# A change to a kernel

A Trainium2 kernel in raw Bass. Each change is traced through the code before it is run; then its result is given, and at the end why.

## The inputs

From the reference program:

~~~python
D_MODEL = 1024
BATCH = 1
SEQ = 256
DEPTH = 2
CHUNK = 64
Q_BLOCK = 128
CONV_WIDTH = 1024
CONV_GROUPS = 16
CONV_K = 3
MLA_HEADS = 16
QK_NOPE = 64
QK_ROPE = 32
V_DIM = 64
Q_LORA = 256
KV_LORA = 128
ROPE_THETA = 10000.0
N_BRANCH = 2
D_FF_DENSE = 2816
N_EXPERTS = 8
TOP_K = 2
D_FF_EXPERT = 1792
N_DENSE = (DEPTH + 1) // 2
N_MOE = DEPTH // 2
EPS = 1e-6
IN_SIZES = (CONV_WIDTH, CONV_WIDTH, CONV_WIDTH, Q_LORA, KV_LORA + QK_ROPE, N_BRANCH * D_MODEL)
IN_COLS = sum(IN_SIZES)
kernel_name = "hybrid_shortconv_mla_moe_trunk"
_drawn_inputs = setup_inputs
def setup_inputs(seed: int = 0) -> dict:
    key = jax.random.key(seed)
    ks = jax.random.split(key, 32)
    def nrm(k, shape, fan_in):
        return jax.random.normal(k, shape, jnp.float32) * (fan_in ** -0.5)
    def gain(k, shape):
        return 1.0 + 0.05 * jax.random.normal(k, shape, jnp.float32)
    x = jax.random.normal(ks[0], (BATCH, SEQ, D_MODEL), jnp.float32)
    offset = jax.random.randint(ks[1], (BATCH,), 0, 64, dtype=jnp.int32) * CHUNK
    positions = offset[:, None] + jnp.arange(SEQ, dtype=jnp.int32)[None, :]
    H = MLA_HEADS
    return {
        "x": x,
        "positions": positions,
        "norm_mix": gain(ks[2], (DEPTH, D_MODEL)),
        "w_in": nrm(ks[3], (DEPTH, D_MODEL, IN_COLS), D_MODEL),
        "b_gate": 0.02 * jax.random.normal(ks[4], (DEPTH, N_BRANCH * D_MODEL), jnp.float32),
        "conv_w": nrm(ks[5], (DEPTH, CONV_K, 1, CONV_WIDTH), CONV_K),
        "w_conv_out": nrm(ks[6], (DEPTH, CONV_WIDTH, D_MODEL), CONV_WIDTH),
        "norm_q": gain(ks[7], (DEPTH, Q_LORA)),
        "norm_kv": gain(ks[8], (DEPTH, KV_LORA)),
        "w_uq": nrm(ks[9], (DEPTH, Q_LORA, H * (QK_NOPE + QK_ROPE)), Q_LORA),
        "w_ukv": nrm(ks[10], (DEPTH, KV_LORA, H * (QK_NOPE + V_DIM)), KV_LORA),
        "w_attn_out": nrm(ks[11], (DEPTH, H * V_DIM, D_MODEL), H * V_DIM),
        "w_mix_out": nrm(ks[12], (DEPTH, D_MODEL, D_MODEL), D_MODEL),
        "norm_ffn": gain(ks[13], (DEPTH, D_MODEL)),
        "dense_w_gate": nrm(ks[14], (N_DENSE, D_MODEL, D_FF_DENSE), D_MODEL),
        "dense_w_up": nrm(ks[15], (N_DENSE, D_MODEL, D_FF_DENSE), D_MODEL),
        "dense_w_down": nrm(ks[16], (N_DENSE, D_FF_DENSE, D_MODEL), D_FF_DENSE),
        "router_w": nrm(ks[17], (N_MOE, D_MODEL, N_EXPERTS), D_MODEL),
        "moe_w_gate": nrm(ks[18], (N_MOE, N_EXPERTS, D_MODEL, D_FF_EXPERT), D_MODEL),
        "moe_w_up": nrm(ks[19], (N_MOE, N_EXPERTS, D_MODEL, D_FF_EXPERT), D_MODEL),
        "moe_w_down": nrm(ks[20], (N_MOE, N_EXPERTS, D_FF_EXPERT, D_MODEL), D_FF_EXPERT),
        "norm_final": gain(ks[21], (D_MODEL,)),
    }
def setup_inputs(seed=0):
    import zlib
    import numpy as np
    out = dict(_drawn_inputs(seed))
    spreads = {}
    factors = {'norm_q': 2.828, 'norm_kv': 3.466}
    for name, (base, spread) in spreads.items():
        noise = np.random.default_rng([zlib.crc32(name.encode()), seed]).standard_normal(out[name].shape)
        drawn = base * np.exp(spread * noise) if base else spread * noise
        out[name] = __import__('jax').numpy.asarray(drawn.astype(out[name].dtype))
    for name, factor in factors.items():
        out[name] = (out[name] * factor).astype(out[name].dtype)
    return out
~~~

## The kernel

This version passes the check below. Parts that the changes do not touch are left out, as marked.

~~~python
from contextlib import ExitStack
import concourse.bass as bass
import numpy as np
from concourse import mybir
F32 = mybir.dt.float32
F32R = mybir.dt.float32r
I32 = mybir.dt.int32
U32 = mybir.dt.uint32
ACT = mybir.ActivationFunctionType
ALU = mybir.AluOpType
AX = mybir.AxisListType.X
ds = bass.ds
P = 128
D = 1024
KC = D // P
S = 256
NT = S // P
DEPTH = 2
CHUNK = 64
CONV_K = 3
HEADS, NOPE, ROPE, VD = 16, 64, 32, 64
QK = NOPE + ROPE
RH = ROPE // 2
Q_LORA, KV_LORA = 256, 128
LAT = Q_LORA + KV_LORA + ROPE
LC = (Q_LORA + KV_LORA) // P
F_DENSE, F_EXPERT, EXPERTS = 2816, 1792, 8
EPS = 1e-6
THETA = 10000.0
SCALE = float(QK) ** -0.5
MASKED = -1e30
NB = 512
HB = 256
HC = HB // P
SLOT = 2048
G_CHUNKS = ((0, 3), (3, 3), (6, 2))
COL_B, COL_C, COL_U, COL_LAT, COL_G = 0, D, 2 * D, 3 * D, 3 * D + LAT
BLK_LAT, BLK_CU, BLK_B, BLK_GATE0, BLK_UQ, BLK_UKV, BLK_CONV, BLK_GATE, BLK_CONV1, BLK_ATT, BLK_MIX, MIXER = (
    0, 1, 5, 7, 8, 9, 10, 11, 14, 15, 17, 19)
DENSE = F_DENSE // HB
MIX = (0, MIXER + DENSE)
FFN = (MIXER, 2 * MIXER + DENSE)
SLAB_SIZES = tuple(n * NB for _, n in G_CHUNKS)
LAT_SIZES = tuple(n * LAT for _, n in G_CHUNKS)
UQ_SIZES = (2 * NB,) * 3
UKV_SIZES = (2 * NB, NB, NB)
FFN_SIZES = (SLOT,) * 3
def mixer_sizes(b):
    return {BLK_LAT: LAT_SIZES, BLK_UQ: UQ_SIZES, BLK_UKV: UKV_SIZES, MIXER: FFN_SIZES}.get(b, SLAB_SIZES)
def weight_slot(block, j):
    if isinstance(block, int) and (block >= MIX[1] or (block, j) == (MIX[1] - 1, 2)):
        return (j + 1) % 3
    return j
def free_after(block, j):
    return {(MIX[1] - 1, 2): (0, MIX[1]), (MIX[1], 0): (1, MIX[1]), (MIX[1], 1): (2, MIX[1] - 1)}.get((block, j), (j, block))
def raw_value(block, j, first):
    if j == 2:
        return 16 * (block + 1)
    doubled = {MIX[0]: 0, FFN[0]: 0, MIX[1]: DENSE, FFN[1]: DENSE}[first]
    return 16 * (first + doubled) + (32 if first in FFN else 16) * (block - first + 1)
GRANULE_AHEAD = {6 * g + s: (BLK_GATE + g + 1, j) for g in range(2) for s, j in ((2, 0), (4, 1), (6, 2))}
GRANULE_AHEAD.update({14: (BLK_CONV1, 0), HEADS + 2: (BLK_CONV1, 1)})
PAIR_CU, PAIR_B, PAIR_GATE0, PAIR_UQ, PAIR_UKV, PAIR_CONV, PAIR_GATE, PAIR_CONV1, PAIR_ATT, PAIR_MIX, PAIRS = (
    0, 4, 6, 7, 10, 14, 15, 18, 19, 21, 23)
GATE_BLK = (BLK_GATE0, BLK_GATE, BLK_GATE + 1, BLK_GATE + 2)
GATE_PAIR = (PAIR_GATE0, PAIR_GATE, PAIR_GATE + 1, PAIR_GATE + 2)
GATE_SLOTS = 6
HALF = F_EXPERT // 2
HN, HK = HALF // 2, HALF // P
FIRST_KEY = 4096.0
GU_N = 2 * KC
STEPS = 2 * EXPERTS
ROUNDS = 2
RAW_SLOTS, W_SLOTS, SLOT_W = 12, 6, 1024
GRANULES = [(r, k, n) for r in range(ROUNDS) for k in range(STEPS + 1) for n in range(GU_N + HK)
            if (k < STEPS if n < GU_N else k > 0)]
SEQ = {g: i for i, g in enumerate(GRANULES)}
PER_ROUND = len(GRANULES) // ROUNDS
def granule_width(n):
    return HALF if n < GU_N else D
PAIRS_E = EXPERTS // 2
SMALL = P // 2
def is_small(k):
    return k % 4 >= 2
def small_steps(r, k):
    return 2 * (PAIRS_E * r + k // 4) + k % 4 - 2
SPLITS = []
# ... lines 88 to 93 stand in the diff
BETWEEN = {(STEPS - 1, 22): ("hidden", STEPS - 1, 0)}
for p in range(PAIRS_E):
    k = 4 * p
    BETWEEN[k, 11], BETWEEN[k, 13] = ("gate", p, 0), ("sel", p, 0)
    for q, n in enumerate((3, 9)):
        BETWEEN[k + 1, n], BETWEEN[k + 2, n] = ("hidden", k, q), ("hidden", k + 1, q)
    BETWEEN[k + 3, 5] = ("hidden", k + 2, 0)
    if p:
        BETWEEN[k, 5] = ("hidden", k - 1, 0)
        for q, n in enumerate((1, 5, 7, 11)):
            BETWEEN[k + 2, n] = ("back", p - 1, q)
    if p < PAIRS_E - 1:
        for i, at in enumerate(((2, 13), (2, 15), (3, 1), (3, 3), (3, 7), (3, 9), (3, 11), (3, 13))):
            BETWEEN[k + at[0], at[1]] = (("tokens_hi", "tokens_lo")[i // 4], p + 1, i % 4)
BETWEEN_ORDER = [BETWEEN[at] for at in sorted(BETWEEN)]
TURN = {what: i for i, what in enumerate(BETWEEN_ORDER)}
def build_trunk(nc, x, positions, norm_mix, w_in, b_gate, conv_w, w_conv_out, norm_q, norm_kv, w_uq, w_ukv,
                w_attn_out, w_mix_out, norm_ffn, dense_w_gate, dense_w_up, dense_w_down, router_w,
                moe_w_gate, moe_w_up, moe_w_down, norm_final, out):
    ctx = ExitStack()
    with ctx:
        sizeof = 4
        at = [(nc.sbuf_base + 31) // 32 * 32]
        def place(name, shape, dt=F32):
            t = nc.alloc_sbuf_tensor_at(name, shape, dt, offset=at[0])
            at[0] += (int(np.prod(shape[1:])) * sizeof + 31) // 32 * 32
            return t
        def regions(*groups):
            start, end, got = at[0], at[0], []
            for group in groups:
                at[0] = start
                got += [place(*t) for t in group]
                end = max(end, at[0])
            at[0] = end
            return got
        def sem(name):
            return ctx.enter_context(nc.semaphore(name))
        raw = place("raw", [P, 2, 3, SLOT])
        w_hi = place("w_hi", [P, 3, SLOT], F32R)
        w_lo = place("w_lo", [P, 3, SLOT], F32R)
        h = place("h", [P, NT, D])
        aT_hi, aT_lo, xT0, fold = regions(
            [("aT_hi", [P, KC, S], F32R), ("aT_lo", [P, KC, S], F32R)],
            [("xT0", [P, KC, 3 * P], F32R), ("fold", [P, HALF], F32R)])
        ident = place("ident", [P, P])
        mask = place("mask", [P, 3 * P])
        cos = place("cos", [P, NT, RH])
        sin = place("sin", [P, NT, RH])
        COL_LAT_GAIN, COL_NORM = DEPTH * CONV_K * KC, DEPTH * (CONV_K * KC + LC)
        NCOL = COL_NORM + 2 * DEPTH * KC
        cols = place("cols", [P, NCOL])
        rwt = place("rwt", [P, KC * EXPERTS])
        expert_gate = place("expert_gate", [P, NT, EXPERTS])
        rope_k = place("rope_k", [P, 4, NT, RH])
        k_rope = place("k_rope", [P, NT, ROPE])
        small = place("small", [P, 64])
        sq_sum, var = small[:, 0:2], small[:, 2:4]
        rstd = [small[:, 42 + 2 * N:44 + 2 * N] for N in range(2 * DEPTH + 1)]
        lat_sq, lat_var, lat_rstd = small[:, 6:10], small[:, 10:14], small[:, 14:18]
        minus_half = small[:, 18:22]
        neg_max = small[:, 22:24]
        gain0 = small[:, 52:52 + KC]
        row_sum = small[:, 24:26]
        row_inv = (small[:, 26:28], small[:, 32:34])
        lat_scale = small[:, 28:32]
        mixed, y_hi, y_lo = regions(
            [("mixed", [P, NT, D])],
            [("y_hi", [P, D], F32R), ("y_lo", [P, D], F32R)])
        gates, xn_hi, xn_lo, _, hg = regions(
            [("gates", [P, NT, 2 * D])],
            [("xn_hi", [P, NT, D], F32R), ("xn_lo", [P, NT, D], F32R)],
            [("hg_pad", [P, NT, D]), ("hg", [P, NT, D])])
        xs, lT_hi, lT_lo, y1_hi, y1_lo = regions(
            [("xs", [P, NT, D])],
            [("lT_hi", [P, LC, S], F32R), ("lT_lo", [P, LC, S], F32R)],
            [("y1_hi", [P, D], F32R), ("y1_lo", [P, D], F32R)])
        (proj, zT, q, k, v, sg_buf, hid_buf, hT_hi_buf, hT_lo_buf, rt, gain, sel, selT, slot_no, token_slot, chosen, tri, ones, tri_r, ones_r, counts, flag, iota_i, shift, key, key_base, top, order, rank_of, moved, slot_sorted, gate_sorted, slot_gate, ang, turns, rowc, row0, pos_i, posf, freq) = regions(
            [("proj", [P, 3, NT, D]), ("zT", [P, KC, S])],
            [("q", [P, NT, HEADS * QK]), ("k", [P, NT, HEADS * QK]), ("v", [P, NT, HEADS * VD])],
            [("sg_buf", [P, HALF]), ("hid_buf", [P, HALF]),
             ("hT_hi_buf", [P, HALF], F32R), ("hT_lo_buf", [P, HALF], F32R),
# ... lines 175 to 200 left out
        assert at[0] <= nc.sbuf_usable_end, at[0] - nc.sbuf_usable_end
# ... lines 202 to 233 left out
        e_raw_in = [sem(f"e_raw_in{s}") for s in range(RAW_SLOTS)]
        e_hi_made, e_lo_made, e_used, e_silu_made, e_hid_made, e_hid_tr, e_hT_hi_made, e_hT_lo_made = (sem(n) for n in (
            "e_hi_made", "e_lo_made", "e_used", "e_silu_made", "e_hid_made", "e_hid_tr", "e_hT_hi_made", "e_hT_lo_made"))
# ... lines 237 to 285 left out
        def raw_of(i, n=1):
            at_slot = (i + RAW_SLOTS // 2) % RAW_SLOTS
            return raw_slot[:, at_slot:at_slot + n, 0:granule_width(GRANULES[i][2])]
        def split_of(slots, m):
            i, n = SPLITS[m]
            at_slot = (i + 2) % W_SLOTS
            return slots[:, at_slot:at_slot + n, 0:granule_width(GRANULES[i][2])]
# ... lines 293 to 296 left out
        def w_of(slots, i):
            return slots[:, (i + 2) % W_SLOTS, 0:granule_width(GRANULES[i][2])]
# ... lines 299 to 312 left out
        def second_round(eng, round_of, after=None):
# ... lines 314 to 321 left out
        def _(sp):
            loaded_reg = sp.alloc_register("loaded")
            def load(b, j, first, parts, settled=False):
                at_span_start = isinstance(b, int) and b == first
                before = {FFN[0]: MIX[0], MIX[1]: FFN[0], FFN[1]: MIX[1]}.get(first) if at_span_start else first
                loaded = raw_value(b - 1, j, before) if settled or b >= 1 else None
                if not isinstance(b, int):
                    sp.reg_mov(loaded_reg, loaded)
                    loaded = sp.snap(loaded_reg)
                if settled or b >= 2:
                    sp.wait_ge(lo_made[j], b - 1)
                if settled or b >= 1:
                    sp.wait_ge(raw_in[j], loaded)
                for dst, src in parts:
                    sp.dma_start(dst, src).then_inc(raw_in[j], 16)
            def slot(b, j, n, width):
                return raw[:, b % 2, j, 0:n * width].rearrange("p (c n) -> p c n", n=width)
            def slab(b, first, w, col, width=NB):
                for j, (c0, n) in enumerate(G_CHUNKS):
                    load(b, j, first, [(slot(b, j, n, width), w[:, c0:c0 + n, col:col + width])])
            def chunks(w):
                return w.rearrange("(c p) n -> p c n", p=P)
            def gate_up(b, i, first, w_gate, w_up, settled):
                for j in range(2):
                    dst = raw[:, b % 2, j, :].rearrange("p (c w n) -> p c w n", w=2, n=HB)
                    load(b, j, first, [(dst[:, :, n, :], w[:, 4 * j:4 * j + 4, ds(i * HB, HB)])
                                       for n, w in enumerate((w_gate, w_up))], settled)
            def down(b, i, first, w_down):
                load(b, 2, first, [(slot(b, 2, HC, D), w_down[:, ds(i * HC, HC), :])], True)
            def ffn(F, first, n, w_gate, w_up, w_down):
                gate_up(F, 0, first, w_gate, w_up, True)
                with sp.Fori(1, n) as i:
                    gate_up(F + i, i, first, w_gate, w_up, True)
                    down(F + i - 1, i - 1, first, w_down)
                down(F + n - 1, n - 1, first, w_down)
            sp.dma_start(row0[:, :], norm_mix[0].rearrange("(c p) -> c p", p=P)).then_inc(row0_in, 16)
            def input_half(u):
                part = slice(u * NB, (u + 1) * NB)
                sp.dma_start(h[:, :, part], x[0].rearrange("(t p) d -> p t d", p=P)[:, :, part]).then_inc(h_in[u], 16)
            input_half(0)
            for L in range(DEPTH):
                B = MIX[L]
                w_in_c = chunks(w_in[L])
                if L == 0:
                    for c, j, at_c in FIRST:
                        if c == 2:
                            input_half(1)
                        sp.dma_start(raw[:, 0, j, at_c * LAT:(at_c + 1) * LAT], w_in_c[:, c, COL_LAT:COL_LAT + LAT]).then_inc(
                            raw_in[LAST_OF[c]] if c in LAST_OF else first_in[c], 16)
                else:
                    slab(B + BLK_LAT, B, w_in_c, COL_LAT, LAT)
                for s, col in enumerate((COL_C, COL_C + NB, COL_U, COL_U + NB, COL_B, COL_B + NB)):
                    slab(B + BLK_CU + s, B, w_in_c, col)
                slab(B + BLK_GATE0, B, w_in_c, COL_G)
                for j in range(3):
                    b = B + BLK_UQ
                    load(b, j, B, [(slot(b, j, 2, NB), chunks(w_uq[L])[:, :, j * NB:(j + 1) * NB])])
                for j, (c0, n) in enumerate(((0, 2), (2, 1), (3, 1))):
                    b = B + BLK_UKV
                    load(b, j, B, [(raw[:, b % 2, j, 0:n * NB], w_ukv[L][:, c0 * NB:(c0 + n) * NB])])
                slab(B + BLK_CONV, B, chunks(w_conv_out[L]), 0)
                for g in range(1, 4):
                    slab(B + GATE_BLK[g], B, w_in_c, COL_G + g * NB)
                slab(B + BLK_CONV1, B, chunks(w_conv_out[L]), NB)
                for u in range(2):
                    slab(B + BLK_ATT + u, B, chunks(w_attn_out[L]), u * NB)
                for u in range(2):
                    slab(B + BLK_MIX + u, B, chunks(w_mix_out[L]), u * NB)
                if L == 0:
                    ffn(FFN[0], FFN[0], DENSE, chunks(dense_w_gate[0]), chunks(dense_w_up[0]), chunks(dense_w_down[0]))
                else:
                    def expert_loads(r):
                        experts_at = {}
                        for i in range(PER_ROUND * r, PER_ROUND * (r + 1)):
                            _, k, n = GRANULES[i]
                            if n == 0 and k % 2 == 0:
                                if k == 0:
                                    experts_at[0] = 0
                                else:
                                    if k == 2:
# ... lines 402 to 419 stand in the diff
                sp.wait_ge(xs_made, t + 1)
                sp.dma_start(out[0, t * P:(t + 1) * P, :], xs[:, t, :]).then_inc(stored, 16)
            sp.wait_ge(stored, 16 * NT)
        @block.gpsimd
        def _(pool):
            links = [0]
            def link(ins):
                links[0] += 1
                ins.then_inc(pool_link, 1)
                pool.wait_ge(pool_link, links[0])
            for t in range(NT):
                pool.dma_start(pos_i[:, t:t + 1], positions[0, t * P:(t + 1) * P].rearrange("(p o) -> p o", o=1)).then_inc(pos_in, 16)
            link(pool.memset(ident[:, :], 0.0))
            pool.affine_select(out=ident[:, :], in_=ident[:, :], compare_op=ALU.not_equal, fill=1.0, base=0,
                               pattern=[[-1, P]], channel_multiplier=1).then_inc(ident_made, 1)
            pool.memset(minus_half, -0.5)
            link(pool.memset(mask[:, :], 0.0))
            pool.memset(mask[0:CHUNK, CHUNK:P], MASKED)
            pool.memset(mask[0:CHUNK, 2 * P + CHUNK:3 * P], MASKED)
            pool.memset(lat_scale[:, 0:2], 1.0 / Q_LORA)
            pool.memset(lat_scale[:, 2:4], 1.0 / KV_LORA)
            inv_freq = np.float32(THETA) ** (-np.arange(0, ROPE, 2, dtype=np.float32) / np.float32(ROPE))
            for n in range(RH):
                last = pool.memset(freq[:, n:n + 1], float(inv_freq[n]))
            last.then_inc(consts_made, 1)
            def norm_root(N):
                pool.wait_ge(sq_act, N + 1)
                pool.wait_ge(sq_dve, N + 1)
                link(pool.tensor_scalar(var, sq_sum, 1.0 / D, EPS, ALU.mult, ALU.add))
                pool.tensor_tensor(rstd[N], var, minus_half[:, 0:2], ALU.pow).then_inc(rstd_made, 1)
            norm_root(0)
            pool.dma_start(rwt[:, :].rearrange("p (c e) -> p c e", e=EXPERTS),
                           router_w[0].rearrange("(c p) e -> p c e", p=P)).then_inc(router_in, 16)
            pool.dma_start(gates[:, 0, :], b_gate[0].partition_broadcast(P)).then_inc(bias_in, 16)
            pool.dma_start(gates[:, 1, :], b_gate[0].partition_broadcast(P)).then_inc(bias_in, 16)
            for L in range(DEPTH):
                if L:
                    norm_root(2 * L)
                pool.wait_ge(lat_squared, 4 * (L + 1))
                link(pool.tensor_tensor(lat_var, lat_sq, lat_scale, ALU.mult))
                link(pool.tensor_scalar(lat_var, lat_var, EPS, None, ALU.add))
                link(pool.tensor_tensor(lat_rstd, lat_var, minus_half, ALU.pow))
                pool.wait_ge(rstd_made, 2 * L + 1)
                for n in range(2):
                    pool.tensor_tensor(lat_rstd[:, 2 * n:2 * n + 2], lat_rstd[:, 2 * n:2 * n + 2], rstd[2 * L],
                                       ALU.mult).then_inc(lat_rstd_made, 1)
                pool.wait_ge(o_made, HEADS * (L + 1))
                if L == 1:
                    pool.dma_start(gain[:, :], norm_ffn[1].partition_broadcast(P)).then_inc(gain_in, 16)
                    pool.iota(iota_i[:, :], pattern=[[1, S]], base=1, channel_multiplier=0).then_inc(iota_made, 1)
                    link(pool.memset(ones[:, :], 1.0))
                    pool.affine_select(out=tri[:, :], in_=ones[:, :], compare_op=ALU.is_ge, fill=0.0, base=0,
                                       pattern=[[1, P]], channel_multiplier=-1).then_inc(iota_made, 1)
                norm_root(2 * L + 1)
                if L == 0:
                    pool.wait_ge(m_made, 4)
                    for t in range(NT):
                        pool.dma_start(gates[:, t, :], b_gate[1].partition_broadcast(P)).then_inc(bias_in, 16)
            pool.wait_ge(weighed, 2 * NT)
            pool.wait_ge(gain_in, 16)
            pool.dma_start(gain[:, :], norm_final.partition_broadcast(P)).then_inc(gain_in, 16)
            norm_root(4)
        @block.scalar
        def _(act):
            def hi(b, j, n, first, settled=False):
                act.wait_ge(raw_in[j], raw_value(b, j, first))
                if settled or b >= 1:
                    reader, value = free_after(b, j) if isinstance(b, int) else (j, b)
                    act.wait_ge(used[reader], value)
                act.activation(w_hi[:, weight_slot(b, j), 0:n], raw[:, b % 2, j, 0:n], ACT.Copy).then_inc(hi_made[j], 1)
            def his(L, b):
                first = MIX[L] if b < MIXER else FFN[L]
                for j in range(3 if b < MIXER else 2):
                    hi(MIX[L] + b, j, mixer_sizes(b)[j], first)
            def square_tile(N):
                wait_residual(act, N)
                act.activation(xs[:, 0, :], h[:, 0, :], ACT.Square, accum_out=sq_sum[:, 0:1]).then_inc(sq_act, 1)
            def transposed_hi(use, dst, banks=range(4)):
                for n in banks:
                    act.wait_ge(tr_made, 4 * use + n + 1)
# ... lines 500 to 513 left out
            def mixer(L):
# ... lines 515 to 569 left out
                hi(B + BLK_UQ, 0, UQ_SIZES[0], B)
                for n in range(4):
                    act.wait_ge(prod_made, 4 * L + n + 1)
                    act.activation(bT_hi[:, 2 * n:2 * n + 2, :], acc[:, 2 * n:2 * n + 2, :], ACT.Copy).then_inc(prod_hi, 1)
                for j in (1, 2):
                    hi(B + BLK_UQ, j, UQ_SIZES[j], B)
                act.wait_ge(prod_lo, 4 * (L + 1))
                for j in range(3):
                    hi(B + BLK_UKV, j, UKV_SIZES[j], B)
                    out_copy(L, PAIR_UQ + j, lambda t: q[:, t, j * NB:(j + 1) * NB])
                for c in range(4):
                    wait_out(act, L, PAIR_UKV + c, 1)
                    src = bank[2 * ((PAIR_UKV + c) % 2) + 1][:, :].rearrange("p (h d) -> p h d", d=NOPE + VD)
                    act.activation(k[:, 1, :].rearrange("p (h d) -> p h d", d=QK)[:, 4 * c:4 * c + 4, 0:NOPE],
                                   src[:, :, 0:NOPE], ACT.Copy).then_inc(kv_act, 1)
                    act.activation(v[:, 1, :].rearrange("p (h d) -> p h d", d=VD)[:, 4 * c:4 * c + 4, :],
                                   src[:, :, NOPE:], ACT.Copy).then_inc(act_out[1], 1)
                    if c == 0:
                        hi(B + BLK_CONV, 0, SLAB_SIZES[0], B)
                for j in (1, 2):
                    hi(B + BLK_CONV, j, SLAB_SIZES[j], B)
                his(L, BLK_GATE)
                act.wait_ge(heads_ready, 6 * (L + 1))
                out_copy(L, PAIR_CONV, lambda t: mixed[:, t, 0:NB])
                for n in range(HEADS + 3):
                    if n < HEADS:
                        act.wait_ge(qk_tr, HEADS * L + n + 1)
                        if n:
                            act.wait_ge(s_made, HEADS * L + n)
                        act.activation(qkT[0:QK, :], bank[B_QK][0:QK, :], ACT.Copy).then_inc(qk_in, 1)
                    if 1 <= n <= HEADS:
                        act.wait_ge(max_made, 2 * (HEADS * L + n))
                        if n >= 2:
                            act.wait_ge(p_tr, HEADS * L + n - 1)
                            act.wait_ge(inv_made, HEADS * L + n - 1)
                        act.activation(p_buf[:, 0:P], s_buf[:, 0:P], ACT.Exp, bias=neg_max[:, 0:1],
                                       accum_out=row_sum[:, 0:1]).then_inc(p_made, 1)
                        act.activation(p_buf[:, P:3 * P], s_buf[:, P:3 * P], ACT.Exp, bias=neg_max[:, 1:2],
                                       accum_out=row_sum[:, 1:2]).then_inc(p_made, 1)
                    if 2 <= n <= HEADS + 1:
                        act.wait_ge(p_tr, HEADS * L + n - 1)
                        if n >= 3:
                            act.wait_ge(o_made, HEADS * L + n - 2)
                        act.activation(pT[:, :], bank[B_PT][:, 0:3 * P], ACT.Copy).then_inc(p_in, 1)
                    if n == HEADS + 2:
                        transposed_hi(4 * L + 1, aT_hi, (0, 1))
                    if n in GRANULE_AHEAD:
                        b, j = GRANULE_AHEAD[n]
                        hi(B + b, j, SLAB_SIZES[j], B)
                hi(B + BLK_CONV1, 2, SLAB_SIZES[2], B)
                transposed_hi(4 * L + 1, aT_hi, (2, 3))
                hi(B + BLK_ATT, 0, SLAB_SIZES[0], B)
                for t in range(NT):
                    wait_read(act, L, GATE_PAIR[3], t)
                    act.activation(gates[:, t, :], gates[:, t, :], ACT.Sigmoid).then_inc(gate_made, 1)
                    hi(B + BLK_ATT, t + 1, SLAB_SIZES[t + 1], B)
                his(L, BLK_ATT + 1)
                hi(B + BLK_MIX, 0, SLAB_SIZES[0], B)
                transposed_hi(4 * L + 2, bT_hi, (0, 1))
                for j in (1, 2):
                    hi(B + BLK_MIX, j, SLAB_SIZES[j], B)
                transposed_hi(4 * L + 2, bT_hi, (2, 3))
                his(L, BLK_MIX + 1)
                if L == 0:
                    hi(B + MIXER, 0, SLOT, FFN[0])
                    residual_hi(1, 3, (0,))
                    hi(B + MIXER, 1, SLOT, FFN[0])
                    residual_hi(1, 3, (1,))
                else:
                    expert_hi(0)
                    residual_copies((0, 1))
                    expert_hi(2)
                    square_tile(3)
                    residual_copies((2,))
                    expert_hi(4)
            def residual_copies(banks):
                for n in banks:
                    act.wait_ge(tr_made, 28 + n + 1)
                    act.activation(hT[:, 2 * n:2 * n + 2, :], bank[B_T + n][:, :].rearrange("p (c s) -> p c s", s=S),
                                   ACT.Copy).then_inc(hT_act, 1)
# ... lines 650 to 657 stand in the diff
                        act.wait_ge(e_used, W_BEFORE[i + n - 1] + 1)
                    act.activation(split_of(hi_slot, m), raw_of(i, n), ACT.Copy).then_inc(e_hi_made, 1)
            def silu(F, fb):
                for t in range(NT):
                    act.wait_ge((gu_made, used[1])[t], (fb + 1, F + 1)[t])
                    act.activation(sg[:, t, :], bank[B_GU + t][:, 0:HB], ACT.Silu,
                                   scale=rstd[1][:, t:t + 1]).then_inc(silu_made, 1)
            def hidden_hi(fb, dst=hT_hi):
                act.wait_ge(hid_tr, fb + 1)
                act.activation(dst[:, :, :], bank[B_HT][:, :].rearrange("p (c s) -> p c s", s=S), ACT.Copy).then_inc(hT_hi_made, 1)
            def ffn_step(F, fb, first, ahead):
                hi(F - 1, 2, SLOT, first, True)
                hidden_hi(fb - 1)
                if ahead:
                    hi(F + 1, 0, SLOT, first, True)
                    silu(F, fb)
                    hi(F + 1, 1, SLOT, first, True)
            act.dma_start(rowc[0:COL_LAT_GAIN, :], conv_w.rearrange("l k o (c p) -> (l k o c) p", p=P)).then_inc(rows_in, 16)
            r = COL_LAT_GAIN
            for part in (norm_q, norm_kv, norm_mix, norm_ffn):
                n = DEPTH * part.shape[1] // P
                act.dma_start(rowc[r:r + n, :], part.rearrange("l (c p) -> (l c) p", p=P)).then_inc(rows_in, 16)
                r += n
            act.wait_ge(ident_made, 1)
            act.activation(neg_max[:, 0:1], ident[:, 0:1], ACT.Copy)
            mixer(0)
            square_tile(1)
            F = FFN[0]
            hi(F + 1, 0, SLOT, F, True)
            act.wait_ge(rstd_made, 2)
            silu(F, 0)
            hi(F + 1, 1, SLOT, F, True)
            with act.Fori(1, DENSE - 1) as i:
                ffn_step(F + i, i, F, True)
            ffn_step(F + DENSE - 1, DENSE - 1, F, False)
            hi(F + DENSE - 1, 2, SLOT, F, True)
            silu(F + DENSE - 1, DENSE - 1)
            hi(MIX[1], 0, LAT_SIZES[0], MIX[1])
            hidden_hi(DENSE - 1, hT_last_hi)
            hi(MIX[1], 1, LAT_SIZES[1], MIX[1])
            mixer(1)
            act.wait_ge(rstd_made, 4)
            for t in range(NT):
                act.wait_ge(weighed, 2 + t + 1)
                act.activation(xn_hi[:, t, :], hg[:, t, :], ACT.Copy, scale=rstd[3][:, t:t + 1]).then_inc(xn_hi_made, 1)
            act.wait_ge(lmax_made, 1)
            for t in range(NT):
                act.activation(rt[:, t, 5, 0:1], rt[:, t, 4, 0:1], ACT.Exp, scale=rstd[3][:, t:t + 1]).then_inc(lexp_made, 1)
            def tokens_of(b):
                return bank[b][:, 0:3 * P].rearrange("p (c s) -> p c s", c=2)
            def pair_hi(r, p, q, b):
                act.wait_ge(x_hi_tr, 4 * (PAIRS_E * r + p) + q + 1)
                act.activation(xT[p % 2][:, 2 * q:2 * q + 2, 0:P + SMALL], tokens_of(b), ACT.Copy).then_inc(x_hi_in, 1)
            def pair_lo(r, p, q, b):
                act.wait_ge(x_lo_tr, 4 * (PAIRS_E * r + p) + q + 1)
                dst = xT[p % 2][:, 2 * q:2 * q + 2, :]
                act.activation(dst[:, :, P + SMALL:2 * P], tokens_of(b)[:, :, P:P + SMALL], ACT.Copy)
                act.activation(dst[:, :, 2 * P:3 * P], tokens_of(b)[:, :, 0:P], ACT.Copy).then_inc(x_lo_in, 1)
            def sel_transposed(r, p, b):
                act.wait_ge(selT_tr, PAIRS_E * r + p + 1)
                act.activation(selT[:, p % 2, :, :], bank[b][:, :].rearrange("p (x s) -> p x s", s=S), ACT.Copy).then_inc(selT_in, 1)
            def slot_gates(r, p, b):
                act.wait_ge(gate_tr, PAIRS_E * r + p + 1)
                act.activation(slot_gate[:, p % 2, :], bank[b][:, 0:2], ACT.Copy).then_inc(gate_in, 1)
            def fold_low(r, k, banks, part):
                s = small_steps(r, k)
                act.wait_ge(e_used, SEQ[r, k, (KC, GU_N)[part] - 1] + 1)
                if 2 * s + part:
                    act.wait_ge(e_folded, 2 * s + part)
                for u in range(2):
                    act.activation(fold[:, u * HN:(u + 1) * HN], bank[banks[u]][:, 0:HN], ACT.Copy).then_inc(e_fold_made, 1)
            def expert_silu(r, k, rows):
                if is_small(k):
                    act.wait_ge(e_folded, 2 * small_steps(r, k) + 1)
                else:
                    act.wait_ge(e_used, SEQ[r, k, KC - 1] + 1)
                if r or k:
                    act.wait_ge(e_hid_made, 2 * (STEPS * r + k))
                for u in range(2):
                    act.activation(sg_buf[0:rows, u * HN:(u + 1) * HN], bank[B_GATE[u]][0:rows, 0:HN], ACT.Silu).then_inc(e_silu_made, 1)
            def hidden_hi_half(r, k, q, b):
                act.wait_ge(e_hid_tr, 2 * (STEPS * r + k) + q + 1)
                if is_small(k):
                    act.activation(hT_small[:, :, 0, :], bank[b][:, 0:HK * SMALL].rearrange("p (c s) -> p c s", s=SMALL),
                                   ACT.Copy).then_inc(e_hT_hi_made, 2)
                else:
                    c0, c1 = ((0, 4), (4, HK))[q]
                    act.activation(hT_hi_buf[:, c0 * P:c1 * P], bank[b][:, 0:(c1 - c0) * P], ACT.Copy).then_inc(e_hT_hi_made, 1)
            def output_hi(r, e):
                act.wait_ge(e_used, SEQ[r, 2 * e + 2, GU_N + HK - 1] + 1)
# ... lines 748 to 751 left out
            def experts(r):
# ... lines 753 to 772 left out
                for i in range(PER_ROUND * r, PER_ROUND * (r + 1)):
                    _, k, n = GRANULES[i]
                    if i % 2 and i + W_SLOTS < PER_ROUND * (r + 1):
                        expert_hi(i - 1 + W_SLOTS)
                    if k < STEPS and is_small(k):
# ... lines 778 to 781 left out
                        elif n == GU_N:
# ... lines 783 to 786 left out
                    if n == GU_N + HK - 1 and k % 2 == 0:
# ... lines 788 to 792 left out
        def _(dve):
# ... lines 794 to 860 left out
            def mixer(L):
# ... lines 862 to 949 left out
                for c in range(4):
                    wait_out(dve, L, PAIR_UKV + c, 0)
                    src = heads_of(bank[2 * ((PAIR_UKV + c) % 2)][:, :], NOPE + VD)
                    link(dve.tensor_copy(heads_of(k[:, 0, :], QK)[:, 4 * c:4 * c + 4, 0:NOPE], src[:, :, 0:NOPE]))
                    dve.tensor_copy(heads_of(v[:, 0, :], VD)[:, 4 * c:4 * c + 4, :], src[:, :, NOPE:]).then_inc(dve_out[0], 1)
# ... lines 955 to 1067 left out
            def expert_lo(first):
                for m in sorted({SPLIT_OF[first], SPLIT_OF[first + 1]}):
                    i, n = SPLITS[m]
                    dve.wait_ge(e_hi_made, m + 1)
                    dve.tensor_tensor(split_of(lo_slot, m), raw_of(i, n), split_of(hi_slot, m).bitcast(F32),
                                      ALU.subtract).then_inc(e_lo_made, 1)
# ... lines 1074 to 1137 left out
            def by_rank(dst, src):
                for t in range(NT):
                    last = dve.tensor_tensor(moved[:, t, :, :], rank_of[:, :, :], src[:, t, :].unsqueeze(1).to_broadcast([P, EXPERTS, EXPERTS]),
# ... lines 1141 to 1179 left out
            def expert_hidden(r, k, rows):
                if is_small(k):
                    dve.wait_ge(e_folded, 2 * small_steps(r, k) + 2)
                else:
                    dve.wait_ge(e_used, SEQ[r, k, GU_N - 1] + 1)
# ... lines 1185 to 1189 left out
            def hidden_lo_half(r, k, q, b):
                dve.wait_ge(e_hT_hi_made, 2 * (STEPS * r + k) + q + 1)
                if is_small(k):
                    dve.tensor_tensor(hT_small[:, :, 1, :], bank[b][:, 0:HK * SMALL].rearrange("p (c s) -> p c s", s=SMALL),
                                      hT_small[:, :, 0, :].bitcast(F32), ALU.subtract).then_inc(e_hT_lo_made, 2)
                    return
                c0, c1 = ((0, 4), (4, HK))[q]
                dve.tensor_tensor(hT_lo_buf[:, c0 * P:c1 * P], bank[b][:, 0:(c1 - c0) * P],
                                  hT_hi_buf[:, c0 * P:c1 * P].bitcast(F32), ALU.subtract).then_inc(e_hT_lo_made, 1)
            def experts(r):
# ... lines 1200 to 1205 left out
                for q, b in enumerate(B_XLO):
                    dve.wait_ge(x_lo_tr, 4 * (EXPERTS // 2 * r) + q + 1)
                    src, dst = bank[b][:, 0:3 * P].rearrange("p (c s) -> p c s", c=2), xT[0][:, 2 * q:2 * q + 2, :]
                    dve.tensor_copy(dst[:, :, P + SMALL:2 * P], src[:, :, P:P + SMALL])
                    dve.tensor_copy(dst[:, :, 2 * P:3 * P], src[:, :, 0:P]).then_inc(x_lo_in, 1)
# ... lines 1211 to 1229 left out
                for i in range(PER_ROUND * r, PER_ROUND * (r + 1)):
                    _, k, n = GRANULES[i]
                    if i % 2 and i + W_SLOTS < PER_ROUND * (r + 1):
                        expert_lo(i - 1 + W_SLOTS)
                    if k < STEPS and n == (GU_N + 3 if is_small(k) else GU_N - 1):
                        expert_hidden(r, k, SMALL if is_small(k) else P)
                    between(k, n)
                    if n == GU_N + HK - 1 and k % 2 == 0:
# ... lines 1238 to 1245 left out
        def _(pe):
# ... lines 1247 to 1272 left out
            def transpose_tokens(src, use, halves=(0, 1), at_bank=(4, 5, 6, 7)):
                for u in halves:
                    for n in (2 * u, 2 * u + 1):
                        for c in (2 * n, 2 * n + 1):
                            for t in range(NT):
                                last = pe.transpose(bank[at_bank[n]][:, (c % 2) * S + t * P:(c % 2) * S + (t + 1) * P],
                                                    src(t)[:, c * P:(c + 1) * P], ident[:, :])
# ... lines 1280 to 1295 left out
            def mixer(L):
# ... lines 1297 to 1374 left out
                for n in range(HEADS + 3):
# ... lines 1376 to 1391 left out
                    if n < HEADS:
# ... lines 1393 to 1399 left out
                        for m, src in enumerate((q, k)):
                            for t in range(NT):
                                last = pe.transpose(bank[B_QK][0:QK, m * S + t * P:m * S + (t + 1) * P],
                                                    src[:, t, n * QK:(n + 1) * QK], ident[:, :])
# ... lines 1404 to 1432 left out
                def half(src, u, sem_ready, value):
                    def transposes():
                        pe.wait_ge(sem_ready, value)
                        transpose_tokens(src, tr_made, (u,))
# ... lines 1437 to 1532 left out
            def gather(r, p, q, b, src, made):
                for c in range(2):
                    for t in range(NT):
                        last = pe.matmul(bank[b][:, c * (P + SMALL):(c + 1) * (P + SMALL)], src[:, t, (2 * q + c) * P:(2 * q + c + 1) * P],
# ... lines 1537 to 1567 left out
            def hidden_half_transposes(r, k, q, b):
                pe.wait_ge(e_hid_made, 2 * (STEPS * r + k) + 2)
                if is_small(k):
                    for c in range(HK):
                        last = pe.transpose(bank[b][:, c * SMALL:(c + 1) * SMALL], hid_buf[0:SMALL, c * P:(c + 1) * P], ident[0:SMALL, 0:SMALL])
                    last.then_inc(e_hid_tr, 2)
                else:
                    for n, c in enumerate(range(4) if q == 0 else range(4, HK)):
# ... lines 1576 to 1586 left out
            def gate_up_granule(r, k, n):
# ... lines 1588 to 1597 left out
                pe.wait_ge(e_lo_made, SPLIT_OF[i] + 1)
# ... lines 1599 to 1607 left out
            def down_granule(r, k, n):
                i, c, half = SEQ[r, k, n], n - GU_N, (k - 1) % 2
# ... lines 1610 to 1613 left out
                pe.wait_ge(e_lo_made, SPLIT_OF[i] + 1)
                part = slice(c * P, (c + 1) * P)
                for u in range(2):
                    cols_u = slice(u * NB, (u + 1) * NB)
                    dst, b_hi, b_lo = bank[B_Y[u]][:, :], w_of(hi_slot, i)[:, cols_u], w_of(lo_slot, i)[:, cols_u]
                    start, stop = half == 0 and c == 0, half == 1 and c == HK - 1
# ... lines 1620 to 1624 left out
            def experts(r):
# ... lines 1626 to 1658 left out
                for k in range(STEPS + 1):
                    for n in range(GU_N + HK):
                        if (r, k, n) in SEQ:
                            if n < GU_N:
# ... lines 1663 to 1665 left out
                        if k < STEPS and is_small(k):
                            if n == KC + 2:
                                add_folded(r, k, B_GATE, 0)
                            elif n == GU_N + 2:
# ... lines 1670 to 1676 left out
_INS = ["x", "positions", "norm_mix", "w_in", "b_gate", "conv_w", "w_conv_out", "norm_q", "norm_kv", "w_uq", "w_ukv",
        "w_attn_out", "w_mix_out", "norm_ffn", "dense_w_gate", "dense_w_up", "dense_w_down", "router_w",
        "moe_w_gate", "moe_w_up", "moe_w_down", "norm_final"]
# ... lines 1680 to 1694 left out
~~~

## The check

Each version is built for the chip and then run in the instruction-level simulator with its race detector on. The run must end, and the outputs must be finite and agree with the reference within bounds. A version can fail by a data race, a semaphore race, a deadlock, NaN or inf, wrong values, a read of memory that it has not written, or a refusal by the build. The simulator fills memory that was never written with NaN and refuses most reads of bytes that still belong to an earlier tile. The race detector takes semaphore waits and drains, with what follows from them, as order. Queue order serves between TensorE's matmuls and transposes, except in the row-tile case below; on another engine it does not order a compute instruction's write after an earlier compute instruction's read, whatever the distance. It also counts as data races, when nothing orders them, two engines on one PSUM bank and 32-partition quadrant, reads included; two matmuls from different row tiles of one tiling mode into one bank and quadrant; and two Pool instructions in which different Q7 cores both read or both write the same 16 partitions, the cores being counted from each operand's start partition. A wait on an engine's compute instruction covers its earlier compute instructions. Most reads of SBUF or PSUM bytes last written under another tensor's name are refused, padding included.

## Change 1, to the kernel above

~~~diff
--- before.py
+++ after.py
@@ -88,6 +88,10 @@
 for i in range(0, len(GRANULES), 2):
     SPLITS += [(i, 2)] if granule_width(GRANULES[i][2]) == granule_width(GRANULES[i + 1][2]) else [(i, 1), (i + 1, 1)]
 SPLIT_OF = {i + x: m for m, (i, n) in enumerate(SPLITS) for x in range(n)}
+LANDED, arrivals = {}, [0] * RAW_SLOTS
+for i, n in SPLITS:
+    arrivals[i % RAW_SLOTS] += 2 if n == 2 and GRANULES[i][2] == KC - 1 else 1
+    LANDED[i] = 16 * arrivals[i % RAW_SLOTS]
 def slot_history(slots):
     return [i - slots if i >= slots else None for i in range(len(GRANULES))]
 RAW_BEFORE, W_BEFORE = slot_history(RAW_SLOTS), slot_history(W_SLOTS)
@@ -402,18 +406,25 @@
                                         sp.wait_ge(order_made, 1)
                                     at_rank = sorted_at(k // 4, k // 2 % 2)
                                     experts_at[k // 2] = sp.value_load(order[0:1, at_rank:at_rank + 1], min_val=0, max_val=EXPERTS - 1)
+                            if i not in LANDED:
+                                continue
+                            m = SPLIT_OF[i]
+                            granules = SPLITS[m][1]
                             if RAW_BEFORE[i] is None:
                                 s = (i + RAW_SLOTS // 2) % RAW_SLOTS
                                 sp.wait_ge(lo_made[s % 6 // 2], MIX[1] + (BLK_MIX, BLK_MIX + 1)[s < RAW_SLOTS // 2] + 1)
                             else:
-                                sp.wait_ge(e_lo_made, SPLIT_OF[RAW_BEFORE[i]] + 1)
-                            if n < GU_N:
-                                w, c, col = (moe_w_gate, moe_w_up)[n // KC][0], n % KC, k % 2 * HALF
-                                src = w[ds(experts_at[k // 2], 1), c * P:(c + 1) * P, col:col + HALF]
-                            else:
-                                row = ((k - 1) % 2 * HK + n - GU_N) * P
-                                src = moe_w_down[0][ds(experts_at[(k - 1) // 2], 1), row:row + P, :]
-                            sp.dma_start(raw_of(i)[:, 0, :], src.rearrange("o p n -> (o p) n")).then_inc(e_raw_in[i % RAW_SLOTS], 16)
+                                sp.wait_ge(e_lo_made, SPLIT_OF[RAW_BEFORE[i + granules - 1]] + 1)
+                            parts = ((i, 1), (i + 1, 1)) if granules == 2 and n == KC - 1 else ((i, granules),)
+                            for at, count in parts:
+                                n = GRANULES[at][2]
+                                if n < GU_N:
+                                    w, c, col = (moe_w_gate, moe_w_up)[n // KC][0], n % KC, k % 2 * HALF
+                                    src = w[ds(experts_at[k // 2], 1), c * P:(c + count) * P, col:col + HALF]
+                                else:
+                                    row = ((k - 1) % 2 * HK + n - GU_N) * P
+                                    src = moe_w_down[0][ds(experts_at[(k - 1) // 2], 1), row:row + count * P, :]
+                                sp.dma_start(raw_of(at, count), src.rearrange("o (a p) n -> p (o a) n", p=P)).then_inc(e_raw_in[i % RAW_SLOTS], 16)
                     expert_loads(0)
                     second_round(sp, expert_loads)
             for t in range(NT):
@@ -650,8 +661,7 @@
             def expert_hi(first):
                 for m in sorted({SPLIT_OF[first], SPLIT_OF[first + 1]}):
                     i, n = SPLITS[m]
-                    for x in range(i, i + n):
-                        act.wait_ge(e_raw_in[x % RAW_SLOTS], 16 * (x // RAW_SLOTS + 1))
+                    act.wait_ge(e_raw_in[i % RAW_SLOTS], LANDED[i])
                     if W_BEFORE[i] is None:
                         act.wait_ge(used[i // 2], MIX[1] + BLK_MIX + 2)
                     else:
~~~

### Trace

1. Hunks in order.
 - Module level adds `LANDED` and `arrivals`: for each split start, the cumulative expected value of `e_raw_in[i % RAW_SLOTS]`.
 - `expert_loads` skips granules that start no split. It waits on `e_lo_made` for the last granule's predecessor and writes one or two raw slots per DMA. Increments go to `e_raw_in[i % 12]` of the start.
 - `expert_hi` waits once, for `LANDED[i]`, before reading `raw_of(i, n)`.

2. Granule layout. HK = 896/128 = 7 and GU_N = 16. Step k=0 holds n=0..15 at i=0..15. Step k=1 holds 23 granules at 16..38, k=2 holds 39..61 and k=3 starts at 62. Odd k starts even, and even k≥2 starts odd. Step k=15 is 338..360 and k=16 is 361..367, so PER_ROUND = 368. It is even, so no split crosses a round.

3. Which splits are pairs?
 - Odd k: (n0,n1)..(n14,n15),(n16,n17)..(n20,n21). Then n22 (1024 wide) meets the next n0 (896), giving two singles such as 38 and 39.
 - Even k≥2: the pairs are (n1,n2),(n3,n4),(n5,n6),(n7,n8)..(n13,n14). Next come singles n15 and n16 (54, 55), then (n17,n18)..(n21,n22).
 - At 360/361, (k15,n22) and (k16,n16) are both 1024 wide, so they form a pair across steps.

4. Does each merged DMA fetch the right rows? For n<16 the slice is `c * P:(c + count) * P`. Pair (n14,n15) gives c=6, rows 768..1023, within 1024. Pair (n6,n7) of odd k stays within the gate matrix. Pair (n7,n8) crosses from gate to up, and `n == KC - 1` sends it as two DMAs: gate c=7 into slot i and up c=0 into slot i+1. Both granules have the same k, so `col` and the expert agree. Rebinding `n` does no harm, because `_, k, n = GRANULES[i]` at the top of the loop body assigns it anew.

5. The cross-step pair 360/361 is the suspicious one: is one contiguous fetch right? For 360, `row = ((15-1)%2*7 + 6)*128` = 768 with expert (15-1)//2 = 7. Granule 361 needs (15%2*7 + 0)*128 = 896 with expert (16-1)//2 = 7. The DMA reads rows 768..1023 of expert 7, which are exactly those two blocks. Ordinary down pair at k=2, n=17: row 8*128 = 1024, count 2, rows 1024..1279. Last pair 366/367: (7+5)*128 = 1536..1791, ending exactly at 1792.

6. Shape and address. `raw_of(at, count)` is [128, count, width]. The source is [1, count*128, width] rearranged by `"o (a p) n -> p (o a) n"` to [128, count, width], with chunk a in slot a. Dimension o has size one, and the old line also merged it with a neighbour. The destination keeps partitions in dim 0 and steps slots in the free dimension, as the Trainium skill's DMA rules require. `at_slot = (i + 6) % 12` is even for even i, so a pair never wraps: i=4 gives 10,11 and i=6 gives 0,1. The second part of n7/n8 has count 1 at an odd slot, which is fine. Contiguous runs are 3584 or 4096 bytes, and 256 rows are far below the 65,535 descriptor limit.

7. Are the expert registers loaded when needed, given the `continue`? The `value_load` block comes before the skip. It fires at i=0, 39, 85 and so on, and those are also split starts. Granule 38 belongs to k=1 and is sent before 39, using expert 0. No pair needs a register that is loaded only later.

8. Reuse of raw slots. The wait is `SPLIT_OF[RAW_BEFORE[i + granules - 1]] + 1`. For pair (50,51), RAW_BEFORE[51] = 39 is split single 39, later than single 38, so both slots are covered. For pair (12,13) it is split (0,1). `expert_lo` waits for `e_hi_made` m+1 before it subtracts, so both raw readers are done. For the single 39 it is RAW_BEFORE 27, split (26,27). What of the first twelve? The pairs start at s=6,8,10,0,2,4. Slots s and s+1 share `s % 6 // 2` and the half, so one `lo_made` wait serves both.

9. Semaphore arithmetic. The DMA side adds 16 per part to `e_raw_in[i % 12]`; the table adds 2 for `n == 2 and GRANULES[i][2] == KC - 1`, and that condition matches the issue side. Trip values: i=0 gives 16 on sem 0; i=12 gives 32 on sem 0. Single 38 is on sem 2 after 2,14,26: 64. Single 39 is the first use of sem 3: 16, where the old formula would say 64. For pair (46,47), n=7,8, sem 10 has 10,22,34 at 48, then two DMAs bring it to 80. `LANDED[46]` = 16*5 = 80. In the second round the table continues from round 0 through i=368 onward, and the DMA increments accumulate identically. The body of `second_round` is left out, but both engines enter round 1 from the same granule list.

10. Could a partial completion meet a wait? The Trainium skill on DMA semaphores warns that two DMAs in flight on one semaphore can meet an intermediate multiple of 16. Here no reader waits for 64 on sem 10: its only waits are 48 and 80. Value 80 requires all increments of both DMAs. The issue at i=46 follows `e_lo_made` for split 34/35, whose hi already waited for 48. The same holds for any even i, since i-12 is always a split start and its split is consumed before reuse. Odd semaphores carry singles only, and the slot's in-order splits consume an earlier single before the next is issued.

11. The removed loop waited on `e_raw_in` for x = i+1. Slot i+1 is now written by the same DMA, or by the second one on the same semaphore, so the one wait covers its bytes. DVE reads raw after `e_hi_made`, which carries the landing.

12. Does the later reuse wait deadlock? Loading (i,i+1) now needs the lo split that contains i-11. That split needs its own load and weight slots freed by `e_used` about six granules earlier, all below i. The `order_made` wait keeps its place at 39. Loads up to 38 are already sent, and those waiting for i-11 have sources sent long before. No cycle follows.

13. Weighing: the riskiest accesses are the reads of a pair's second raw slot, covered by `act.wait_ge(e_raw_in[i % RAW_SLOTS], LANDED[i])`, and the cross-step fetch 360/361, which step 5 shows contiguous. The double DMA at n=7,8 counts consistently on both sides. A builder objection to the size-one grouping is the only remaining doubt, and it is small. The forecast is that the version passes.

Verdict before the run: it passes the check (chance of passing: 94 in 100).

### Result

The version passed the check. It also gave the right result on a Trainium2 chip.

## Why change 1 passed

A near version failed with a data race:

~~~text
RaceCondition: Single-core race (core 0)
WRITE(raw_49) without proper synchronization with prior op READ(raw_49) which is DVE instruction #715, but this WRITE is only synchronized with DVE instructions through #714. The current op is SDMA packets on HWDGE queue of SP (qSPDynamicHW) engines 0,1,2,3,4,5,6,7,8,9,10,11,12,13,14,15 (#204 on engine 0).
Prior Instruction I-6695 : DVE TensorTensor wait:S[e_hi_made]>=21 out=[dt.float32r@w_lo_51_set+5120:[[6144, 128], [1, 896]]] in=[dt.float32@raw_49_set+9216:[[12288, 128], [1, 896]], dt.float32@w_hi_50_set+5120:[[6144, 128], [1, 896]]] op=AluOpType.subtract  update:S[e_lo_made]++1
[cut]
~~~

From that version to this one:

~~~diff
--- before.py
+++ after.py
@@ -415,5 +415,5 @@
                                 sp.wait_ge(lo_made[s % 6 // 2], MIX[1] + (BLK_MIX, BLK_MIX + 1)[s < RAW_SLOTS // 2] + 1)
                             else:
-                                sp.wait_ge(e_lo_made, SPLIT_OF[RAW_BEFORE[i]] + 1)
+                                sp.wait_ge(e_lo_made, SPLIT_OF[RAW_BEFORE[i + granules - 1]] + 1)
                             parts = ((i, 1), (i + 1, 1)) if granules == 2 and n == KC - 1 else ((i, granules),)
                             for at, count in parts:
~~~

Merging two granules into one load means one DMA writes two raw slots, and their last readers can be different splits. Pairs start at even i, but where widths differ (38 is 1024 wide, 39 is 896) the two granules stay single: splits 19 and 20. Pair (50,51) later overwrites both slots. `SPLIT_OF[RAW_BEFORE[i + granules - 1]] + 1` takes granule 39 and waits for 21, which covers split 20 and, because the DVE issues its splits in order, split 19.

The near version used `RAW_BEFORE[i]`, granule 38, and waited only for 20. Its message fits exactly. The DVE read has `e_hi_made>=21`, so it is split 20. Offset 9216 is raw slot 9, which is (39+6)%12. The w_lo offset 5120 is slot 5, which is (39+2)%6. The write is ordered only through DVE #714 and not #715. The message does not print the write's granule; (50,51) is the pair the code gives.

The rule, from the message and the code: a write must be ordered after every earlier reader of every slot it covers. `LANDED` holds on the landing side: on semaphore 10 the two DMAs at 46 raise it from 48 to 80, and the reader waits for the full 80. The Trainium skill on DMA semaphores says intermediate values do not tell which bytes have landed.

The trace in hindsight. The forecast was right. Step 8 decided it: it tested pair (50,51) against granule 39 and split single 39, the very case of the near version's race. Step 10 has one false statement: on semaphore 10 "its only waits are 48 and 80". The table also gives waits of 16 (i=10), 32 (i=22) and 96 (i=58). Its conclusion stands, since 64 is never awaited there. Step 7 says that the `value_load` block fires at i=0, but there k is 0 and the code only sets `experts_at[0] = 0`; the first `value_load` is at i=39. Step 5 speaks of expert 7, but 7 is only the index into `experts_at`, whose entry is an expert number read from `order`. Both granules use the same entry, so the contiguous fetch is still right. Step 9 rests on the left-out body of `second_round` for the second round. The pass settles, for this build and simulator, the doubt in step 13 about the size-one grouping; the chip run also gave the right result.

To carry over. When single-slot loads are merged into one DMA over several ring slots, check that the reuse wait covers the last reader of every slot written, above all where the earlier occupants were split differently, and that the landing count includes every DMA issued on the semaphore.
